# A change to a kernel

A Trainium2 kernel in Tile. Each change is traced through the code before it is run; then its result is given, and at the end why.

## The inputs

From the reference program:

~~~python
D_MODEL = 1024
BATCH = 1
SEQ = 512
DEPTH = 1
N_MIXERS = 4
QBLOCK = 128
NORM_EPS = 1e-6
NEG_BIG = -1e30
F32 = jnp.float32
DA_HEADS = 8
DA_HEAD_DIM = 64
DA_IN_WIDTH = 3 * DA_HEADS * 2 * DA_HEAD_DIM
NSA_HEADS = 16
NSA_KV_GROUPS = 2
NSA_HEAD_DIM = 64
NSA_QBLOCK = 64
CMP_BLOCK = 32
CMP_STRIDE = 16
CMP_HIDDEN = 256
SEL_BLOCK = 64
N_SELECT = 8
WINDOW = 512
NSA_IN_WIDTH = NSA_HEADS * NSA_HEAD_DIM + 6 * NSA_KV_GROUPS * NSA_HEAD_DIM + 3 * NSA_HEADS
GDN_HEADS = 8
GDN_HEAD_DIM = 128
GDN_CHUNK = 64
GDN_IN_WIDTH = 4 * GDN_HEADS * GDN_HEAD_DIM + 2 * GDN_HEADS
CONV_WIDTH = 4
LRU_WIDTH = D_MODEL
LRU_BLOCKS = 4
LRU_C = 8.0
N_GROUPS = 4
EXPERTS_PER_GROUP = 4
N_EXPERTS = N_GROUPS * EXPERTS_PER_GROUP
TOP_K_IN_GROUP = 2
D_EXPERT = 512
DEPTH_2 = 2
CHUNK = 64
HEAD_DIM = 64
ROPE_THETA = 10000.0
EPS = 1e-6
NEG = -1e30
A_HEADS = 8
IDX_HEADS = 4
IDX_DIM = 64
IDX_TOPK_MAX = 256
B_HEADS = 8
B_PAST_CHUNKS = 8
B_REL_CLIP = 256
C_HEADS = 8
D_HEADS = 8
D_KV_HEADS = 2
def setup_inputs(seed=0):
    out = dict(first_inputs(seed))
    for name, value in second_inputs(seed + 1).items():
        if name != "x":
            out[name + "_2"] = value
    return out
def setup_inputs(seed=0):
    import zlib
    import numpy as np
    out = dict(_drawn_inputs(seed))
    spreads = {}
    factors = {'da_q_norm': 3.175,
     'da_k_norm': 2.86,
     'da_lambda_k2': 5.115,
     'moe_b_group': 3.511,
     'moe_b_router': 16.874,
     'idx_k_ln_b_2': 45.192,
     'sinks_2': 37.552,
     'ffn_conv_b_2': 8.668,
     'norm_ffn': 3.338,
     'norm_mix_g_2': 3.858,
     'idx_k_ln_g_2': 8.0,
     'rel_bias_2': 4.61}
    for name, (base, spread) in spreads.items():
        noise = np.random.default_rng([zlib.crc32(name.encode()), seed]).standard_normal(out[name].shape)
        drawn = base * np.exp(spread * noise) if base else spread * noise
        out[name] = jnp.asarray(drawn.astype(out[name].dtype))
    for name, factor in factors.items():
        out[name] = (out[name] * factor).astype(out[name].dtype)
    return out
~~~

## The kernel

This version passes the check below. Parts that the changes do not touch are left out, as marked.

~~~python
import numpy as np
import concourse.bass as bass
from concourse import mybir
F32 = mybir.dt.float32
F32R = mybir.dt.float32r
BF = mybir.dt.bfloat16
I32 = mybir.dt.int32
AF = mybir.ActivationFunctionType
OP = mybir.AluOpType
AX = mybir.AxisListType
PSUM = bass.MemoryType.PSUM
DRAM = bass.MemoryType.DRAM
T, D, P = 512, 1024, 128
NT, NK = T // P, D // P
BIG = 1e36
NEG = -1e30
MARK = -3e38
D_FF = 2816
LAM0 = 0.2
SKIP = 4096
_CST = {}
def _constants():
    p = np.arange(P, dtype=np.float32)[:, None]
    parts = []
    def put(name, a):
        a = np.ascontiguousarray(np.broadcast_to(a, (P, a.shape[-1])).astype(np.float32))
        _CST[name] = (sum(x.shape[1] for x in parts), a.shape[1])
        parts.append(a)
    m = np.arange(T, dtype=np.float32)[None, :]
    j = np.arange(P, dtype=np.float32)[None, :]
    put("ident", (p == j).astype(np.float32))
    d = p - m + 384.0
    put("dist", np.where(d >= 0, d, BIG))
    put("upto", (p <= m).astype(np.float32))
    inv = np.float32(1) / np.power(10000.0, np.arange(0, 64, 2, dtype=np.float32).astype(np.float64) / 64).astype(np.float32)
    ang = np.arange(T, dtype=np.float32)[:, None] * inv[None, :]
    c, s = np.cos(ang.astype(np.float64)), np.sin(ang.astype(np.float64))
    c2, s2 = np.concatenate([c, c], 1), np.concatenate([-s, s], 1)
    put("ropec", np.concatenate([c2.T, c2.T], 0))
    put("ropes", np.concatenate([s2.T, s2.T], 0))
    put("tropec", c2.reshape(NT, P, 64).transpose(1, 0, 2).reshape(P, -1))
    put("tropes", s2.reshape(NT, P, 64).transpose(1, 0, 2).reshape(P, -1))
    sk = np.arange(256)[None, :] - 128
    cd = np.arange(P)[:, None] // 64 - np.floor_divide(sk, 64)
    put("wmask", np.where((cd >= 0) & (cd <= 2), 0.0, BIG))
    put("four", np.array([[4.0, 3.0, 2.0, 1.0]]))
    put("before", (p < j).astype(np.float32))
    put("iota", j)
    put("tokhi", np.broadcast_to((np.arange(NT)[:, None] * 128.0 - SKIP), (NT, 16)).reshape(1, -1))
    put("toklo", np.broadcast_to(p, (P, NT * 16)))
    return np.concatenate(parts, 1)
# ... lines 52 to 65 left out
class K:
# ... lines 67 to 82 left out
        pool, bufs = (pool, 2) if pool else (self.wp, self.nh)
        h = pool.tile([P, 1024], F32R, name="wh", tag="wh", bufs=bufs)
# ... lines 85 to 91 left out
        r = self.wp.tile([P, 2048], F32, name="wr", tag="wr", bufs=self.nr)
# ... lines 93 to 95 left out
    def mm3(self, out, wh, wl, xh, xl, first, last, swap=False):
        mm = self.nc.tensor.matmul
# ... lines 98 to 105 left out
    def mmt(self, name="mm"):
        return self.pp.tile([P, 512], F32, name=name, tag="mm", bufs=self.nmm)
    def pst(self, name="s"):
        return self.pp.tile([P, 512], F32, name=name, tag="s", bufs=self.ns)
    def ptt(self, name="t"):
        return self.pp.tile([P, 512], F32, name=name, tag="t", bufs=self.ntp)
    def pvt(self, name="pv"):
        return self.pp.tile([P, 512], F32, name=name, tag="pv", bufs=self.npv)
    def after(self, us, fn):
        self.later.append([us, fn])
    def emit(self, units):
        for c, fn in units:
            fn()
            for d in self.later:
                d[0] -= c
            due = [d for d in self.later if d[0] <= 0]
            self.later = [d for d in self.later if d[0] > 0]
            for d in due:
                d[1]()
    def flush(self):
        while self.later:
            due, self.later = self.later, []
# ... lines 128 to 130 left out
    def weave(a, b, tail=0):
        out = []
        keep, b = (b[len(b) - tail:], b[:len(b) - tail]) if tail else ([], b)
        for n, units in enumerate((a, b)):
            total, t = sum(c for c, _ in units), 0.0
            for c, fn in units:
                out.append(((t + 0.5 * c) / total, n, len(out), c, fn))
                t += c
        return [(c, fn) for _, _, _, c, fn in sorted(out, key=lambda z: z[:3])] + keep
    def fm(self, w, x, done, sub=8):
        rows, cols = w.shape
        nk = rows // P
        wv = w.rearrange("(k p) n -> p k n", p=P)
        units = []
        raw, ps, hl = {}, {}, {}
        def unit(m, m0, per, k0, k1):
            def fn():
                if m == m0 and k0 == 0:
                    raw[0] = self.load(wv[:, :, m0 * P:(m0 + per) * P], nk, per * P)
                if k0 == 0:
                    ps[m] = self.mmt()
                q = m - m0
                if k0 % 8 == 0:
                    hl[0] = self.split(raw[0][:, k0:min(nk, k0 + 8), q * P:(q + 1) * P], [P, min(nk, k0 + 8) - k0, P])
                h, l = hl[0]
                for k in range(k0, k1):
                    xh, xl = x(k)
                    self.mm3(ps[m], h[:, k % 8], l[:, k % 8], xh, xl, k == 0, k == nk - 1)
                if k1 == nk:
                    done(m, ps.pop(m))
            return fn
        m = 0
        while m * P < cols:
            per = max(1, min(2048 // (nk * P), cols // P - m))
            for q in range(per):
                for k0 in range(0, nk, sub):
                    k1 = min(nk, k0 + sub)
                    units.append(((k1 - k0) * 0.64, unit(m + q, m, per, k0, k1)))
            m += per
        return units
    def tm(self, raws, n, x, done, nk=NK, fine=0):
        ps, st, units = {}, {}, []
        def unit(k0, get, c0, c1, i):
            def fn():
# ... lines 175 to 187 left out
            return fn
        for k0, k1, get in raws:
            step = 1024 // n
            cuts = list(range(k0, k1, 1 if k0 < fine else step)) + [k1]
            for c0, c1 in zip(cuts, cuts[1:]):
                for i in range(NT):
                    units.append(((c1 - c0) * 3 * (n / 2400.0 + 0.003), unit(k0, get, c0, c1, i)))
# ... lines 195 to 224 left out
        at = y.bitcast(F32)
# ... lines 226 to 250 left out
    def norm_lazy(self, g):
        self.norm_begin(g)
        made = []
        def get(k):
            for q in range(len(made), min(NK, k + 3 if k else 1)):
                made.append(q)
# ... lines 257 to 259 left out
    def last_add(self, m, ps):
        if m == 0:
            self.follow[0]()
        self.add_h(m, ps)
        self.follow[1](m)
    def new_acc(self):
        self.acc = self.sm.tile([P, T], F32, name="acc", tag="sq", bufs=3)
    def norm_r(self, want_b=True, now=False):
        nc = self.nc
        ss = self.ptt("ss")
        for n, sq in enumerate((self.acc, self.acc2)):
            for i in range(NT):
                nc.tensor.matmul(ss[:, i:i + 1], lhsT=sq[:, i * P:(i + 1) * P], rhs=self.ones, start=n + i == 0, stop=n == 1,
                                 skip_group_check=True)
        self.rt = self.rsq(ss[:, :NT], NT, 1.0 / D, name="rt")
        def spread():
            th = self.sm.tile([P, NT], F32R, name="rth", tag="rth", bufs=1)
            tl = self.sm.tile([P, NT], F32R, name="rtl", tag="rtl", bufs=1)
            nc.vector.tensor_copy(th, self.rt)
            nc.vector.tensor_tensor(tl, self.rt, th.bitcast(F32), op=OP.subtract)
            pb = self.pst("pb")
            for n, t in enumerate((th, tl)):
                dg = self.sm.tile([P, NT, P], F32R, name="dg", tag="sq", bufs=3)
                nc.vector.tensor_tensor(dg, self.ident[:, None, :].to_broadcast([P, NT, P]),
                                        t.bitcast(F32)[:, :, None].to_broadcast([P, NT, P]), op=OP.mult)
                nc.tensor.matmul(pb, lhsT=self.onesr, rhs=dg.rearrange("p a b -> p (a b)"), start=n == 0, stop=n == 1)
            if now:
                self.rb = pb
                return
            self.rb = self.sm.tile([P, T], F32, name="rb", tag="rb", bufs=1)
            nc.scalar.copy(self.rb, pb)
        if now:
            spread()
        elif want_b:
            self.later.insert(0, [2.5, spread])
    def add_h(self, m, ps):
        self.nc.vector.tensor_tensor(self.h[:, m], ps, self.h[:, m], op=OP.add)
    def rot(self, pool, dst, src, c, s):
        nc = self.nc
        sw = pool.tile([P, T], F32, name="rsw", tag="rsw", bufs=1)
        for b in range(4):
            nc.sync.dma_start(sw[32 * b:32 * b + 32], src[32 * (b ^ 1):32 * (b ^ 1) + 32])
        nc.gpsimd.tensor_tensor(sw, sw, s, op=OP.mult)
        nc.gpsimd.tensor_tensor(src, src, c, op=OP.mult)
        self.after(4, lambda: nc.vector.tensor_tensor(dst, src, sw, op=OP.add))
    def stage_a(self):
        nc, tc, a = self.nc, self.tc, self.a
        w_in, w_out = a["da_w_in"], a["da_w_out"]
        self.nmm, self.ns, self.ntp, self.npv = 4, 2, 1, 1
        with tc.tile_pool(name="pa", bufs=1) as pa:
            xv, wv = a["xT"].rearrange("(k p) t -> p k t", p=P), w_in.rearrange("(k p) n -> p k n", p=P)
            first = self.wp.tile([P, 2048], F32, name="wr", tag="wr", bufs=self.nr).rearrange("p (a b) -> p a b", a=4)
            for k in range(NK):
                nc.sync.dma_start(self.h[:, k], xv[:, k])
                if k < 4:
                    nc.sync.dma_start(first[:, k], wv[:, k, 0:512])
            self.small_loads()
            dist = pa.tile([P, T], F32, name="c_dist")
            nc.sync.dma_start(dist, a["cst"][:, _CST["dist"][0]:_CST["dist"][0] + T])
            lv = pa.tile([P, 2, 64], F32, name="lv", tag="wk", bufs=7)
            ls = pa.tile([P, 2], F32, name="ls")
            gs = pa.tile([P, 2], F32, name="gs")
            le = pa.tile([P, 2], F32, name="le")
            nlam = pa.tile([P, 1], F32, name="nlam")
            x = self.norm_lazy(self.vec("norm_mix"))
            self.after(14, lambda: self.norm_r(want_b=False))
# ... lines 326 to 334 left out
            self.after(8, scalars)
# ... lines 336 to 339 left out
            def project(G, first=None):
                q = pa.tile([P, 4, T], F32, name="qt", tag="qt", bufs=2)
                k = pa.tile([P, 4, T], F32, name="kt", tag="kt", bufs=2)
                v = pa.tile([P, NT, 512], F32, name="v", tag="v", bufs=2)
                qkv[G] = (q, k, v)
                def headnorm(dst, gain, slopes=False):
                    def done(i, ps):
                        rt = self.rt[:, i:i + 1]
                        s = pa.tile([P, 512], F32, name="qs", tag="wk", bufs=7)
                        nc.scalar.activation(s, ps, AF.Copy, scale=rt)
                        sq = self.sm.tile([P, T], F32, name="sq", tag="sq", bufs=3)
                        nc.scalar.activation(sq, s, AF.Square)
                        ss = pa.tile([P, 8], F32, name="qss", tag="qss", bufs=3)
                        nc.vector.tensor_reduce(ss, sq.rearrange("p (a b) -> p a b", b=64), axis=AX.X, op=OP.add)
                        r = self.rsq(ss, 8, 1.0 / 64)
                        def scale():
                            if slopes:
                                nc.vector.tensor_tensor(r, r, steep[:, 8 * G:8 * G + 8], op=OP.mult)
                            nc.vector.tensor_tensor(s.rearrange("p (a b) -> p a b", b=64),
                                                    s.rearrange("p (a b) -> p a b", b=64),
                                                    r[:, :, None].to_broadcast([P, 8, 64]), op=OP.mult)
                        def turn():
                            tp = self.ptt()
                            for hh in range(4):
                                nc.tensor.transpose(tp[:, hh * P:(hh + 1) * P], s[:, hh * P:(hh + 1) * P], self.ident)
                            nc.scalar.activation(dst[:, :, i * P:(i + 1) * P], tp.rearrange("p (a b) -> p a b", a=4),
                                                 AF.Copy, scale=gain)
                        self.after(8, scale)
                        self.after(10, turn)
                    return done
                def vdone(i, ps):
                    nc.scalar.activation(v[:, i], ps, AF.Copy, scale=self.rt[:, i:i + 1])
                return (self.tm_cols(w_in, G * 512, 512, x, headnorm(q, gs[:, 0:1], True), first)
                        + self.tm_cols(w_in, 1024 + G * 512, 512, x, headnorm(k, self.vec("kg")))
                        + self.tm_cols(w_in, 2048 + G * 512, 512, x, vdone))
            def attend(G):
                q, k, v = qkv[G]
                pvs, pt, p2s = {}, {}, {}
                def begin():
                    o[G] = (self.x8("oh"), self.x8("ol"))
                def score(i, hh):
                    n, qs = P * (i + 1), slice(i * P, i * P + P)
                    slope = 2.0 ** -(G * 4 + hh + 1)
                    p2 = p2s[i, hh] = pa.tile([P, 2, T], F32, name="p2", tag="p2", bufs=3)
                    st = pa.tile([P, 4], F32, name="st", tag="st", bufs=4)
                    for c in range(2):
                        b = slice(64 * c, 64 * c + 64)
                        s = self.pst()
                        nc.tensor.matmul(s[:, :n], lhsT=q[b, hh, qs], rhs=k[b, hh, :n], start=True, stop=True)
                        nc.vector.tensor_tensor_reduce(p2[:, c, :n], s[:, :n], dist[:, T - n:T], 1.0, 3e38, OP.add,
                                                       OP.min, st[:, c:c + 1])
                        nc.vector.tensor_scalar(st[:, c:c + 1], st[:, c:c + 1], slope, None, op0=OP.mult)
                        nc.scalar.activation(p2[:, c, :n], p2[:, c, :n], AF.Exp, bias=st[:, c:c + 1], scale=-slope,
                                             accum_out=st[:, 2 + c:3 + c])
                    rc = pa.tile([P, 2], F32, name="rc", tag="rc", bufs=4)
                    nc.vector.reciprocal(rc, st[:, 2:4])
# ... lines 396 to 399 left out
                def turn(i, hh):
# ... lines 401 to 407 left out
                def value(i, hh):
# ... lines 409 to 416 left out
                        onorm(i, pvs.pop(i))
                def onorm(i, pv):
                    s = pa.tile([P, 512], F32, name="os", tag="wk", bufs=7)
                    nc.scalar.copy(s, pv)
                    sq = self.sm.tile([P, T], F32, name="sq", tag="sq", bufs=3)
                    nc.scalar.activation(sq, s, AF.Square)
                    ss = pa.tile([P, 4], F32, name="oss", tag="oss", bufs=2)
                    nc.vector.tensor_reduce(ss, sq.rearrange("p (a b) -> p a b", a=4), axis=AX.X, op=OP.add)
                    r = self.rsq(ss, 4, 1.0 / P)
                    def scale_o():
                        nc.vector.tensor_tensor(s.rearrange("p (a b) -> p a b", a=4),
                                                s.rearrange("p (a b) -> p a b", a=4),
                                                r[:, :, None].to_broadcast([P, 4, P]), op=OP.mult)
                    def turn_o():
                        oh, ol = o[G]
                        qs = slice(i * P, i * P + P)
                        tp = self.ptt()
                        for hh in range(4):
                            nc.tensor.transpose(tp[:, hh * P:(hh + 1) * P], s[:, hh * P:(hh + 1) * P], self.ident)
                        tv = tp.rearrange("p (a b) -> p a b", a=4)
                        nc.scalar.activation(oh[:, :, qs], tv, AF.Copy, scale=gs[:, 1:2])
                        nc.vector.scalar_tensor_tensor(ol[:, :, qs], tv, gs[:, 1:2], oh[:, :, qs].bitcast(F32),
                                                       op0=OP.mult, op1=OP.subtract)
                    self.after(2.5, scale_o)
                    self.after(4, turn_o)
                us = [(i, hh) for i in range(NT) for hh in range(4)]
                units = []
                for t in range(len(us) + 3):
                    parts = []
                    if t < len(us):
                        parts.append((score, us[t], 1.0))
                    if 0 <= t - 2 < len(us):
                        parts.append((turn, us[t - 2], 0.35))
                    if 0 <= t - 3 < len(us):
                        parts.append((value, us[t - 3], 0.5))
                    cost = sum(c * (u[0] + 1) * 0.45 for _, u, c in parts)
                    def fn(parts=parts, t=t):
                        if t == 0:
                            begin()
                        for f, u, _ in parts:
                            f(*u)
                    units.append((cost, fn))
                return units
            out = lambda G, done: self.fm(w_out[G * 512:(G + 1) * 512], lambda k: (o[G][0][:, k], o[G][1][:, k]), done)
            self.emit(project(0, first))
            if self.moe:
                self.moe_begin(pa)
                self.zero_rows(pa)
            p1 = project(1)
            self.emit(self.weave(attend(0), p1))
            self.emit(self.weave(attend(1), out(0, self.add_h), tail=3))
            self.flush()
            if self.moe:
                self.emit(out(1, self.route_step(pa)))
                self.flush()
                self.route()
            else:
                self.emit(out(1, self.add_h))
    def stage_ffn(self, layer):
        nc, tc, a = self.nc, self.tc, self.a
        up, down = a["ffn_w_up_2"][layer], a["ffn_w_down_2"][layer]
        self.nmm, self.ns, self.ntp, self.npv = 6, 1, 1, 0
        HT = 11
        upv = up.rearrange("(k p) n -> p k n", p=P)
        with tc.tile_pool(name="pf", bufs=1) as pf:
            cw, cb = pf.tile([P, 132], F32, name="cw"), pf.tile([P, 44], F32, name="cb")
            for t, n in ((cw, f"cw{layer}"), (cb, f"cb{layer}")):
                nc.gpsimd.dma_start(t, a["vecs"][:, _VEC[n][0]:_VEC[n][0] + _VEC[n][1]])
            x = self.norm_x(self.vec(f"ffn{layer}"))
            self.after(5, self.norm_r)
            raws, outs = {}, {}
            def up_unit(t, c, hid):
                def fn():
                    if c == 0:
                        raw = self.wp.tile([P, 2048], F32, name="wr", tag="wr", bufs=self.nr)
                        raws[t] = raw = raw.rearrange("p (c a b) -> p c a b", c=2, a=NK)
                        for cc in range(2):
                            f0 = (cc * 22 + t) * P
# ... lines 495 to 501 left out
                    self.after(7.6, lambda: conv(t, c, f, ps, hid))
                return (5.1, fn)
            def conv(t, c, f, ps, hid):
# ... lines 505 to 520 left out
                hid.append((hh, hl))
            for half in range(2):
                hid = []
                self.emit([up_unit(half * HT + m, c, hid) for m in range(HT) for c in range(2)])
                self.flush()
                r0 = half * HT * P
                self.emit(self.fm(down[r0:r0 + HT * P], lambda k, hid=hid: hid[k], self.last_add if half else self.add_h))
    def soft_heads(self, pool, heads, begin):
        nc = self.nc
        sbs, pts, pvs = {}, {}, {}
        def score(u, i):
# ... lines 532 to 538 left out
            st = pool.tile([P, 3], F32, name="st", tag="st", bufs=6)
            nc.vector.tensor_tensor_reduce(sb[:, :n], s[:, :n], hd["bias"](i, n), 1.0, 3e38, OP.add, OP.min, st[:, 0:1])
            nc.scalar.activation(sb[:, :n], sb[:, :n], AF.Exp, bias=st[:, 0:1], scale=-1.0, accum_out=st[:, 1:2])
            nc.vector.reciprocal(st[:, 2:3], st[:, 1:2])
            nc.vector.tensor_scalar(sb[:, :n], sb[:, :n], st[:, 2:3], None, op0=OP.mult)
        def turn(u, i):
            n = P * (i + 1)
            if i == 0:
                pts[u] = pool.tile([P, 13, P], F32, name="ptall", tag="ptall", bufs=2)
            sb = sbs.pop((u, i))
            tp = self.ptt()
            for j in range(i + 1):
                nc.tensor.transpose(tp[:, j * P:(j + 1) * P], sb[:, j * P:(j + 1) * P], self.ident)
            nc.scalar.copy(pts[u][:, i:4 * i + 1:3], tp[:, :n].rearrange("p (a b) -> p a b", b=P))
        def value(u, i):
            if i != NT - 1:
                return
            e = u % 2
            if e == 0:
                pvs[u // 2] = self.pvt()
            pv, pt = pvs[u // 2], pts.pop(u)
            for j in range(NT):
                nc.tensor.matmul(pv[64 * e:64 * e + 64, j * P:], lhsT=heads[u]["v"](j), rhs=pt[:, 4 * j:3 * j + 4],
                                 start=j == 0, stop=j == NT - 1, skip_group_check=True)
            if e == 1:
                heads[u]["done"](u // 2, pvs.pop(u // 2))
        us = [(u, i) for u in range(len(heads)) for i in range(NT)]
        units = []
        for t in range(len(us) + 3):
            parts = [(f, us[t - d], c) for f, d, c in ((score, 0, 0.21), (turn, 2, 0.11), (value, 3, 0.11))
                     if 0 <= t - d < len(us)]
            def fn(parts=parts, t=t):
                if t == 0:
                    begin()
                for f, u, _ in parts:
                    f(*u)
            units.append((sum(c * (u[1] + 1) for _, u, c in parts), fn))
        return units
    def y_out(self, y):
        def done(c, pv):
            nc = self.nc
            nc.scalar.copy(y[0][:, c], pv)
            nc.vector.tensor_tensor(y[1][:, c], pv, y[0][:, c].bitcast(F32), op=OP.subtract)
        return done
    def stage_c(self):
        nc, tc, a = self.nc, self.tc, self.a
        w, w_out, rbd = a["even_w_in_2"], a["even_w_out_2"], a["relext"]
        self.nmm, self.ns, self.ntp, self.npv = 4, 2, 1, 1
        self.nsb = 4
        with tc.tile_pool(name="pc", bufs=1) as pc:
            rc, rs = self.cst(pc, "ropec"), self.cst(pc, "ropes")
            tc_, ts_ = self.cst(pc, "tropec"), self.cst(pc, "tropes")
            x = self.norm_x(self.vec("mix0"))
            self.after(5, self.norm_r)
            wv = w.rearrange("(k p) n -> p k n", p=P)
            va = pc.tile([P, NT, 512], F32, name="va", tag="v", bufs=2)
            kk = pc.tile([P, NT, 64], F32, name="kk")
            wi = pc.tile([P, NT, 4], F32, name="wi")
            QK = {}
            def qk_tile(name, c0, n, scale, rope):
# ... lines 599 to 604 left out
                return self.fm(w[:, c0:c0 + n], x, done)
            def va_raw(part, k):
                r = self.wp.tile([P, 2048], F32, name="wr", tag="wr", bufs=self.nr)
# ... lines 608 to 622 left out
            self.emit(va_units(1, d1))
# ... lines 624 to 650 left out
            self.after(10, turn_keys)
            self.emit(qk_tile("qi", 1536, 256, 1.0, True))
            self.flush()
            keep = pc.tile([P, 1280], F32, name="keep")
            ko = [0, 128, 384, 768]
            nc.gpsimd.memset(keep[:, 0:128], 0.0)
            nc.gpsimd.memset(keep[0:64, 64:128], BIG)
            scs = {}
            def index_score(i, hh):
                def fn():
                    n = P * (i + 1)
                    if hh == 0:
                        scs[i] = pc.tile([P, T], F32, name="sc", tag="sc", bufs=2)
                    sc = scs[i]
                    b = slice(64 * (hh % 2), 64 * (hh % 2) + 64)
                    s = self.pst()
                    nc.tensor.matmul(s[:, :n], lhsT=QK["qi", hh // 2][b, i * P:(i + 1) * P], rhs=ki[b, :n], start=True,
                                     stop=True)
                    r = pc.tile([P, T], F32, name="rel", tag="sb", bufs=self.nsb)
                    nc.scalar.activation(r[:, :n], s[:, :n], AF.Relu)
                    if hh == 0:
                        nc.vector.tensor_scalar(sc[:, :n], r[:, :n], wi[:, i, 0:1], 0.0, op0=OP.mult, op1=OP.add)
                    else:
                        nc.vector.scalar_tensor_tensor(sc[:, :n], r[:, :n], wi[:, i, hh:hh + 1], sc[:, :n], op0=OP.mult,
                                                       op1=OP.add)
                    if hh == 3:
                        nc.vector.memset(sc[0:64, n - 64:n], NEG)
                return (0.21 * (i + 1), fn)
            def pick(i, rounds):
                def fn():
                    n = P * (i + 1)
                    sc = scs[i]
                    for r in rounds:
                        m8 = pc.tile([P, 8], F32, name="m8", tag="m8", bufs=2)
                        nc.vector.max(m8, sc[:, :n])
                        nc.vector.match_replace(sc[:, :n], m8, sc[:, :n], MARK)
                        if r == 15:
                            nc.vector.tensor_scalar(keep[:, ko[i]:ko[i] + n], sc[:, :n], MARK, BIG, op0=OP.not_equal,
                                                    op1=OP.mult)
                return (0.18 * (i + 1), fn)
            vb = pc.tile([P, NT, 512], F32, name="vb", tag="v", bufs=2)
            def dvb(i, ps):
                nc.scalar.activation(vb[:, i], ps, AF.Copy, scale=self.rt[:, i:i + 1])
            index, late = [], []
            for i in range(1, NT):
                index += [index_score(i, hh) for hh in range(4)]
                (index if i < NT - 1 else late).extend(pick(i, range(r, r + 2)) for r in range(0, 16, 2))
            self.emit(self.weave(index, qk_tile("qb", 1860, 512, -0.125, False) + qk_tile("kb", 2372, 512, 1.0, False)
                                 + self.tm_cols(w, 2884, 512, x, dvb)))
            yb, ya, mbs = [], [], {}
            def rel_bias(hh):
                def fn():
                    for q in range(hh + (hh > 0), min(8, hh + 2)):
                        make_bias(q)
                def make_bias(hh):
                    hk = pc.tile([P, T], F32, name="hk", tag="hk")
                    nc.sync.dma_start(hk, bass.AP(tensor=rbd.tensor, offset=rbd.offset + hh * 640 + 1,
                                                    ap=[[1, P], [1, T]]))
                    mb = mbs[hh] = pc.tile([P, T], F32, name="mb", tag="mb", bufs=2)
                    nc.gpsimd.tensor_scalar(mb, hk[:, ::-1], -1.0, None, op0=OP.mult)
                    nc.gpsimd.memset(mb[0:64, 448:512], BIG)
                return fn
            def head(kind, hh, v, begin, bias, y):
                c, b = hh // 2, slice(64 * (hh % 2), 64 * (hh % 2) + 64)
                return {"q": lambda i: QK["q" + kind, c][b, i * P:(i + 1) * P], "k": lambda n: QK["k" + kind, c][b, :n],
                        "bias": bias, "v": lambda j: v[:, j, hh * 64:hh * 64 + 64], "begin": begin, "done": self.y_out(y)}
            rel = self.soft_heads(pc, [head("b", hh, vb, rel_bias(hh), lambda i, n, hh=hh: mbs[hh][:, T - n:T], yb)
                                       for hh in range(8)], lambda: yb.extend([self.x8("ybh"), self.x8("ybl")]))
            self.emit(self.weave(rel, self.weave(late, qk_tile("qa", 0, 512, -0.125, True)
                                                 + qk_tile("ka", 512, 512, 1.0, True)) + va_units(0, d0)))
            dsa = self.soft_heads(pc, [head("a", hh, va, lambda: None, lambda i, n: keep[:, ko[i]:ko[i] + n], ya)
                                       for hh in range(8)], lambda: ya.extend([self.x8("yah"), self.x8("yal")]))
            self.emit(self.weave(dsa, self.fm(w_out[512:1024], lambda k: (yb[0][:, k], yb[1][:, k]), self.add_h), tail=2))
            self.emit(self.fm(w_out[0:512], lambda k: (ya[0][:, k], ya[1][:, k]), self.last_add))
    def stage_e(self):
        nc, tc, a = self.nc, self.tc, self.a
        w, w_out = a["odd_w_in_2"], a["odd_w_out_2"]
        self.nmm, self.ns, self.ntp, self.npv = 4, 2, 1, 1
        self.nsb = 4
        with tc.tile_pool(name="pe", bufs=1) as pe:
            rc, rs = self.cst(pe, "ropec"), self.cst(pe, "ropes")
            wm, upto = self.cst(pe, "wmask"), self.cst(pe, "upto", tag="sb", bufs=self.nsb)
            cm = pe.tile([P, T], F32, name="cm")
            nc.gpsimd.dma_start(cm, a["cst"][:, _CST["dist"][0]:_CST["dist"][0] + T])
            nc.vector.tensor_scalar(cm, cm, 1e30, BIG, op0=OP.is_gt, op1=OP.mult)
            x = self.norm_x(self.vec("mix1"))
            self.after(5, self.norm_r)
            wv = w.rearrange("(k p) n -> p k n", p=P)
            vc = pe.tile([P, NT, 512], F32, name="vc")
            vd = pe.tile([P, NT, 128], F32, name="vd")
            fz = pe.tile([P, NT, 8], F32, name="fz")
            qa = pe.tile([65, 8, T], F32, name="qa")
            ka = pe.tile([65, 8, T], F32, name="ka")
            def v_raw(part, k):
                r = self.wp.tile([P, 2048], F32, name="wr", tag="wr", bufs=self.nr)
                r = r[:, :4 * 324].rearrange("p (a b) -> p a b", a=4)
                if part == 0:
                    nc.sync.dma_start(r, wv[:, k:k + 4, 1024:1348])
                else:
                    nc.sync.dma_start(r[:, :, 0:196], wv[:, k:k + 4, 1348:1544])
                    nc.sync.dma_start(r[:, :, 196:324], wv[:, k:k + 4, 2184:2312])
                return r
            def d0(i, ps):
                nc.scalar.activation(vc[:, i, 0:324], ps, AF.Copy, scale=self.rt[:, i:i + 1])
            def d1(i, ps):
# ... lines 756 to 760 left out
            def qk_tile(name, c0, n, scale):
                def done(m, ps):
# ... lines 763 to 766 left out
                    if name == "kd":
# ... lines 768 to 771 left out
                        self.after(4, cross)
                return self.fm(w[:, c0:c0 + n], x, done)
# ... lines 774 to 800 left out
            self.emit(v_units(1, d1))
            forget()
            self.after(8, forget_sum)
            self.emit(qk_tile("kd", 2056, 128, 1.0) + qk_tile("qd", 1544, 512, -0.125))
            self.flush()
            yd, yc, sbs, pts, pvs = [], [], {}, {}, {}
            def w_score(hh, i):
                if hh == 0 and i == 0:
                    yd.extend([self.x8("ydh"), self.x8("ydl")])
# ... lines 810 to 825 left out
                nc.vector.tensor_scalar(sb[:, :n], sb[:, :n], st[:, 3:4], None, op0=OP.mult)
            def w_turn(hh, i):
                n = P if i == 0 else 2 * P
                if i == 0:
                    pts[hh] = pe.tile([P, NT, 256], F32, name="ptw", tag="ptall", bufs=2)
                sb, pt = sbs.pop((hh, i)), pts[hh]
                tp = self.ptt()
                for j in range(n // P):
                    nc.tensor.transpose(tp[:, j * P:(j + 1) * P], sb[:, j * P:(j + 1) * P], self.ident)
                if i:
                    nc.scalar.copy(pt[:, i - 1, P:2 * P], tp[:, 0:P])
                nc.scalar.copy(pt[:, i, 0:P], tp[:, n - P:n])
            def w_value(hh, i):
                if i != NT - 1:
                    return
                c, e, g = hh // 2, hh % 2, hh // 4
                if e == 0:
                    pvs[c] = self.pvt()
                pv, pt = pvs[c], pts.pop(hh)
                for j in range(NT):
                    m = min(2, NT - j) * P
                    nc.tensor.matmul(pv[64 * e:64 * e + 64, j * P:j * P + m], lhsT=vd[:, j, g * 64:g * 64 + 64],
                                     rhs=pt[:, j, :m], start=j == 0, stop=j == NT - 1, skip_group_check=True)
                if e == 1:
                    self.y_out(yd)(c, pvs.pop(c))
            us = [(hh, i) for hh in range(8) for i in range(NT)]
            window = []
            for t in range(len(us) + 3):
                parts = [(f, us[t - d]) for f, d in ((w_score, 0), (w_turn, 2), (w_value, 3)) if 0 <= t - d < len(us)]
                def fn(parts=parts):
                    for f, u in parts:
                        f(*u)
                window.append((0.75, fn))
            self.emit(self.weave(window, self.fm(w[:, 0:512], x, aug(qa, -0.125)) + self.fm(w[:, 512:1024], x, aug(ka, 1.0))
                                 + v_units(0, d0)))
            heads = [{"q": lambda i, hh=hh: qa[:, hh, i * P:(i + 1) * P], "k": lambda n, hh=hh: ka[:, hh, :n],
                      "bias": lambda i, n: cm[:, T - n:T], "v": lambda j, hh=hh: vc[:, j, hh * 64:hh * 64 + 64],
                      "begin": lambda: None, "done": self.y_out(yc)} for hh in range(8)]
            forg = self.soft_heads(pe, heads, lambda: yc.extend([self.x8("ych"), self.x8("ycl")]))
            self.emit(self.weave(forg, self.fm(w_out[512:1024], lambda k: (yd[0][:, k], yd[1][:, k]), self.add_h), tail=2))
            self.emit(self.fm(w_out[0:512], lambda k: (yc[0][:, k], yc[1][:, k]), self.last_add))
    def moe_begin(self, pool):
        nc, tc, a = self.nc, self.tc, self.a
        pr = self.pr
        self.xn = tc.dram_tile([T, D], F32, name="xn")
        self.yb = tc.dram_tile([2 * T, D], F32, name="yb")
        self.wrt = pr.tile([P, NK, 20], F32, name="wrt")
        nc.scalar.dma_start(self.wrt, a["router"].rearrange("(k p) n -> p k n", p=P))
        nc.gpsimd.tensor_tensor(self.wrt, self.wrt, self.vec("norm_ffn")[:, :, None].to_broadcast([P, NK, 20]), op=OP.mult)
        self.before = pr.tile([P, P], BF, name="before")
        self.iota = pr.tile([P, P], BF, name="iota")
        self.tokv = pr.tile([P, NT, 16, 9], BF, name="tokv")
        o = _CST["four"][0]
        f = pool.tile([P, 388], F32, name="cr", tag="wk", bufs=7)
        nc.scalar.dma_start(f, a["cst"][:, o:o + 388])
        self.four = pr.tile([P, 4], F32, name="four")
        nc.gpsimd.tensor_copy(self.four, f[:, 0:4])
        nc.gpsimd.tensor_copy(self.before, f[:, 4:132])
        nc.gpsimd.tensor_copy(self.iota, f[:, 132:260])
        nc.gpsimd.tensor_copy(self.tokv[:, :, :, 0], f[:, 260:324].rearrange("p (a b) -> p a b", a=NT))
        nc.gpsimd.tensor_copy(self.tokv[:, :, :, 1], f[:, 324:388].rearrange("p (a b) -> p a b", a=NT))
        self.onesb = pr.tile([P, P], BF, name="onesb")
        nc.gpsimd.memset(self.onesb, 1.0)
    def zero_rows(self, pool):
        z = pool.tile([P, T], F32, name="zr", tag="wk", bufs=7)
        self.nc.gpsimd.memset(z, 0.0)
        for i in range(2 * NT):
            for c in range(2):
                self.nc.scalar.dma_start(self.yb[i * P:(i + 1) * P, c * T:(c + 1) * T], z)
    def route_step(self, pool):
        nc = self.nc
        g = self.vec("norm_ffn")
        def done(m, ps):
            if ps is not None:
                self.add_h(m, ps)
# ... lines 901 to 906 left out
            def turn():
# ... lines 908 to 919 left out
            self.after(2.6, turn)
        return done
    def route(self):
        nc, pr = self.nc, self.pr
        NE = 16
# ... lines 925 to 931 left out
        parts = self.three
        parts(rt[:, :, None].to_broadcast([P, NT, NE]), 3)
# ... lines 934 to 984 left out
        def weigh():
# ... lines 986 to 1003 left out
            parts(w, 6)
# ... lines 1005 to 1031 left out
    def stage_b(self):
        nc, tc, a = self.nc, self.tc, self.a
        wg, wu, wd = a["moe_w_gate"], a["moe_w_up"], a["moe_w_down"]
        self.nmm, self.ns, self.ntp, self.npv = 4, 1, 2, 1
        NE = 16
        xn, yb, rm = self.xn, self.yb, self.rm
        with tc.tile_pool(name="pb", bufs=1) as pb:
# ... lines 1039 to 1072 left out
            def gate_up(e, x):
                ps = []
                for src in (wg[e], wu[e]):
# ... lines 1076 to 1084 left out
                    ps.append(acc)
                return ps
            def act(e, ps):
# ... lines 1088 to 1093 left out
                def turn():
# ... lines 1095 to 1100 left out
                return (hh, hl), turn
# ... lines 1102 to 1104 left out
            def down(e, hid, raws=None):
# ... lines 1106 to 1124 left out
                if e < NE - 2:
                    nc.gpsimd.indirect_dma_start(out=yb[:, :], in_=y[0], in_offset=None, bounds_check=2 * T - 1,
# ... lines 1127 to 1140 left out
            def spread(acc, e, y, m):
# ... lines 1142 to 1144 left out
            def back():
                ys = []
                for i in range(NT):
                    y = self.xp.tile([P, 2, D], F32, name="yg", tag="x8", bufs=6)
                    for c in range(2):
                        nc.sync.dma_start(y[:, c], yb[c * T + i * P:c * T + (i + 1) * P])
                    z = pb.tile([P, D], F32, name="ysum", tag=("xeh", "xel")[i % 2], bufs=2)
                    ys.append((y, z))
# ... lines 1153 to 1165 left out
            for e in range(NE - 2):
                hid, turn = act(e, ps)
# ... lines 1168 to 1170 left out
                turn()
# ... lines 1172 to 1177 left out
            hid, turn = act(NE - 2, ps)
            turn()
# ... lines 1180 to 1182 left out
            hid2, turn = act(NE - 1, ps)
            yo = down(NE - 2, hid, raws[0])
            turn()
# ... lines 1186 to 1189 left out
            for m in range(NK):
                acc = self.mmt()
                spread(acc, NE - 2, yo, m)
                spread(acc, NE - 1, ye, m)
# ... lines 1194 to 1197 left out
    def overflow(self, pb):
        nc, tc, a = self.nc, self.tc, self.a
        NE = 16
# ... lines 1201 to 1234 left out
    def overflow_block(self, pb, gd, sd, rd, wd, e, b):
        nc, tc, a = self.nc, self.tc, self.a
        with tc.tile_pool(name="pk", bufs=1) as pk:
# ... lines 1238 to 1276 left out
            nc.gpsimd.indirect_dma_start(out=self.yb[:, :], in_=xe, in_offset=None, bounds_check=2 * T - 1, oob_is_err=False,
# ... lines 1278 to 1284 left out
    def final(self):
        nc = self.nc
        self.nmm, self.ns, self.ntp, self.npv = 4, 1, 1, 1
# ... lines 1288 to 1304 left out
    def run(self, stages="abcdefz"):
        nc, tc, a = self.nc, self.tc, self.a
        self.nr, self.nh, self.nl = 3, 2, 2
        self.later, self.nx = [], None
# ... lines 1309 to 1313 left out
        def stage(s, fn):
            self.follow = (lambda: None, lambda m: None) if s in "az" or s == stages[-1] else follows[s]
            fn()
            self.flush()
        with tc.tile_pool(name="hp", bufs=1) as hp, tc.tile_pool(name="xp", bufs=6) as self.xp, \
                tc.tile_pool(name="wp", bufs=3) as self.wp, tc.tile_pool(name="sm", bufs=2) as self.sm:
# ... lines 1320 to 1334 left out
            if "a" in stages or "b" in stages:
                with tc.tile_pool(name="pr", bufs=1) as self.pr:
                    with psum("ppa") as self.pp:
                        if "a" in stages:
                            self.stage_a()
                        else:
                            self.nmm, self.ns, self.ntp, self.npv = 4, 2, 1, 1
                            with tc.tile_pool(name="pt", bufs=1) as pt:
# ... lines 1343 to 1345 left out
                                for k in range(NK):
                                    self.emit([(3, lambda k=k: done(k, None))])
# ... lines 1348 to 1403 left out
~~~

## The check

Each version is built for the chip and then run in the instruction-level simulator with its race detector on. The run must end, and the outputs must be finite and agree with the reference within bounds. A version can fail by a data race, a semaphore race, a deadlock, NaN or inf, wrong values, a read of memory that it has not written, or a refusal by the build. The simulator fills memory that was never written with NaN and refuses most reads of bytes that still belong to an earlier tile. Tile gives a tile its slot at its first write; tiles of one tag take their slots in the order in which the code first writes them, while other ready work may be reordered; a deadlock over slots is found when the kernel is built.

## Change 1, to the kernel above

~~~diff
--- before.py
+++ after.py
@@ -725,7 +725,7 @@
     def stage_e(self):
         nc, tc, a = self.nc, self.tc, self.a
         w, w_out = a["odd_w_in_2"], a["odd_w_out_2"]
-        self.nmm, self.ns, self.ntp, self.npv = 4, 2, 1, 1
+        self.nmm, self.ns, self.ntp, self.npv = 2, 2, 2, 2
         self.nsb = 4
         with tc.tile_pool(name="pe", bufs=1) as pe:
             rc, rs = self.cst(pe, "ropec"), self.cst(pe, "ropes")
~~~

### Trace

1. The only hunk changes the four PSUM counts at the top of `stage_e`. `self.nmm` goes 4 to 2, `self.ns` stays 2, `self.ntp` goes 1 to 2 and `self.npv` goes 1 to 2. These counts are the `bufs` of tags "mm", "s", "t" and "pv", made by `mmt`, `pst`, `ptt` and `pvt`. No shape, index, DMA or operand changes.

2. Space. Each tile is `[P, 512]` F32, which is 2048 bytes per partition, one bank. Before: 4+2+1+1 = 8. After: 2+2+2+2 = 8. The Trainium skill's PSUM page gives 8 banks of 2 KiB per partition, so the new split fills PSUM exactly. A refusal for lack of PSUM does not follow.

3. Do the tags that keep or gain slots lose anything? "s" is unchanged. "t" serves `w_turn` and `soft_heads.turn`, one tile written by transposes and then copied by ScalarE. "pv" opens at even `hh` and is popped at odd `hh`, one alive at a time. A second slot only loosens these waits, so no fault arises there.

4. "mm" in `fm`. `ps[m] = self.mmt()` occurs at `k0 == 0`, and `done(m, ps.pop(m))` at `k1 == nk`. With `sub=8` and `nk` of 8 or 4, one unit opens and closes the accumulator. Tile m=2 needs the slot of m=0, whose matmuls and reader are issued earlier and depend on nothing later. Two slots suffice for `fm`.

5. "mm" in `tm`. The unit order is `for k0, k1, get in raws`, then `for c0, c1 in zip(cuts, cuts[1:])`, then `for i in range(NT)`. The K chunk is the outer loop and the token tile is the inner one. In stage E, `v_raw(part, k)` loads four k rows, 324 columns wide, and `d0(i, ps)` and `d1(i, ps)` take one `ps` per token tile i. The bodies of `tm` and `v_units` are left out, but the dict `ps`, the unit order and the callback signature show one accumulator per i. Of the four counters, only the old `nmm` of 4 could hold four together.

6. First trips by hand, n=324: `step = 1024 // 324 = 3`. With raws over k 0..4 and 4..8 the chunks are (0,3), (3,4), (4,7), (7,8), and each has i = 0,1,2,3, giving 16 units. Chunk (0,3): i=0 first writes mm slot 0, and i=1 first writes slot 1. For i=2 a third tile is first written, and both slots are held. Slot 0 is released only after `done(0, ...)` reads it, which follows the last chunk (7,8) at i=0, the thirteenth unit.

7. Can reordering rescue this? Question: while i=2 waits, can the matmuls of i=0 in the later chunks run first, since they do not touch i=2's tile? Weights must be split for each chunk. The split tile is `tag="wh"` with `bufs` equal to `self.nh`, set by `self.nr, self.nh, self.nl = 3, 2, 2`, or 2 when a pool is passed. Chunk (0,3) takes wh slot 0 and chunk (3,4) takes wh slot 1.

8. Continuing: i=0 and i=1 may advance through chunk (3,4). Chunk (4,7) needs a third "wh" tile, so chunk (0,3)'s tile must be released. That release depends on all its readers, including the matmuls of i=2 and i=3 in chunk (0,3). Those wait for an mm slot, the mm slot waits for i=0 to finish, and i=0 needs chunk (4,7). The cycle is closed on every order. Were the split shared over whole raws, the wh argument would weaken; `step = 1024 // n` matches the 1024-column `wh` tile (3 x 324 = 972), which supports one split per chunk.

9. Where it is met: `self.emit(v_units(1, d1))` comes early in stage E, before `kd` and `qd`, and `v_units(0, d0)` repeats it inside the weave. The weave itself would also share "mm" between `fm` and these accumulators.

10. Weighing. Bank conflicts and stale reads are held off by slot waits, and no value changes. The certain fault is four accumulators open over two slots with the two-slot weight tiles closing the ring. The forecast is a deadlock over slots, found when the kernel is built.

Verdict before the run: it deadlocks (chance of passing: 4 in 100).

### Result

The version deadlocked.

~~~text
DeadlockException: Deadlock detected!
Tile wh_12617 (needed by I-12619, InstTensorCopy from kernel.py::88) is waiting for a slot of tag 'wh' (without tag= or offset=, a tile's tag is its name) of pool 'wp' (bufs=2); all of that tag's slots are held by wh_12529, wh_12573.
Tile mm_12553 (needed by I-12554, InstMatmult from kernel.py::103) is waiting for a slot of tag 'mm' (without tag= or offset=, a tile's tag is its name) of pool 'ppe' (bufs=2); all of that tag's slots are held by mm_12533, mm_12543.
Tile wr_12838 (needed by I-12839, InstDMACopy from kernel.py::94) is waiting for a slot of tag 'wr' (without tag= or offset=, a tile's tag is its name) of pool 'wp' (bufs=3); all of that tag's slots are held by wr_12614, wr_12705, wr_12749.
If the tiles on a line above must be live at the same time, raise bufs= for their tag or give some of them another tag.
  line 1400, in kernel: with tile.TileContext(nc) as tc:
~~~

## Trying a fix

Steps 5 to 8 found this ring. `mm_12553` is the third token accumulator, behind `mm_12533` and `mm_12543`; `wh_12617` is the third weight split, behind `wh_12529` and `wh_12573`. `wr_12838` waits behind them. With this unit order and two weight slots, a repair needs four accumulator banks during `v_units`.

~~~diff
--- before.py
+++ after.py
@@ -106,4 +106,12 @@
     def mmt(self, name="mm"):
         return self.pp.tile([P, 512], F32, name=name, tag="mm", bufs=self.nmm)
+    def lend(self, units):
+        def borrow(fn, make):
+            def run():
+                self.mmt = make
+                fn()
+                del self.mmt
+            return run
+        return [(c, borrow(fn, (self.ptt, self.pvt)[n - 2]) if n in (2, 3) else fn) for n, (c, fn) in enumerate(units)]
     def pst(self, name="s"):
         return self.pp.tile([P, 512], F32, name=name, tag="s", bufs=self.ns)
@@ -799,5 +807,5 @@
             nsk = pe.tile([P, 8], F32, name="nsk")
             nc.vector.tensor_scalar(nsk, self.row("sinks"), -1.0, None, op0=OP.mult)
-            self.emit(v_units(1, d1))
+            self.emit(self.lend(v_units(1, d1)))
             forget()
             self.after(8, forget_sum)
@@ -858,5 +866,5 @@
                 window.append((0.75, fn))
             self.emit(self.weave(window, self.fm(w[:, 0:512], x, aug(qa, -0.125)) + self.fm(w[:, 512:1024], x, aug(ka, 1.0))
-                                 + v_units(0, d0)))
+                                 + self.lend(v_units(0, d0))))
             heads = [{"q": lambda i, hh=hh: qa[:, hh, i * P:(i + 1) * P], "k": lambda n, hh=hh: ka[:, hh, :n],
                       "bias": lambda i, n: cm[:, T - n:T], "v": lambda j, hh=hh: vc[:, j, hh * 64:hh * 64 + 64],
~~~

The split stays 2, 2, 2, 2 and eight banks. Units 2 and 3 of each `v_units` list open token tiles 2 and 3, so these take one "t" and one "pv" bank, leaving one of each for the window, as before the change. Both calls are covered. The risk lies in left-out lines: `v_units` likely returns the list of `tm`, and `tm` likely calls `self.mmt()` inside the first unit of each token tile. Chance of passing: 86 in 100.

The patched version passed the check.

The run confirms that four accumulator banks during each `v_units` pass break the ring with the counts left at 2, 2, 2, 2; the patched version was not run on a chip. The patch cures the fault. It gives up the second "t" and "pv" slots while the borrowed tiles are open. Where `tm` opens its tiles was a guess at left-out lines, which the pass supports. The two wrapped calls were not tested separately.

## Why change 1 failed

A loop that visits all token tiles in one K chunk before the next chunk keeps one accumulator open for each token tile. With fewer slots than that, an open one can finish only if the weights of later chunks can be loaded while the waiting one still holds the early weights. The rule comes from the order of the loops in `tm` and the slot counts. Before the change, `self.nmm` of 4 gave all four token tiles a bank, so two weight slots were enough.

On a chip. The build stops while the instructions are being ordered, so no program exists and nothing reaches a chip.

The trace in hindsight. Steps 5 to 8 decided it and hold: four accumulators open, two banks for them, and two weight slots that cannot move on.

Step 3 is false in part: it says "t" serves `w_turn` and `soft_heads.turn`, "one tile written by transposes". `norm_r` also takes `ss = self.ptt("ss")`, written by matmuls, and it is queued at 5 in this stage. The fault does not depend on it.

Steps 5 and 8 rested on the left-out body of `tm`: one accumulator per i, and one split per chunk. The message settles the two-slot limits and is consistent with both. The build stopped before step 9's second use inside the weave could be judged; in the patched version both uses borrow banks and pass.

To carry over. When a change lowers the buffer count of a PSUM tag, count the accumulators a loop keeps open across its outer K chunks, then see whether a second small tag, here the weight tiles, keeps the open ones from ever finishing.
